# A change to a kernel

A Trainium2 kernel in Tile for eight cores. Each change is traced through the code before it is run; then its result is given, and at the end why.

## The inputs

From the reference program:

~~~python
D_MODEL = 1024
BATCH = 1
SEQ = 256
DEPTH = 2
D_MIX = D_MODEL
GROUP_W = D_MIX // 4
MLA_HEADS = 4
MLA_NOPE = 64
MLA_ROPE = 32
MLA_V = GROUP_W // MLA_HEADS
MLA_Q_LORA = 192
MLA_KV_LORA = 128
ML_HEADS = 4
ML_DH = GROUP_W // ML_HEADS
ML_CHUNK = 64
SC_CH = GROUP_W
SC_WIDTH = 3
DF_HEADS = 4
DF_V = GROUP_W // DF_HEADS
DF_DK = DF_V // 2
Q_BLOCK = 128
ROPE_THETA = 10000.0
N_EXPERTS = 16
N_GROUPS = 4
E_PER_GROUP = N_EXPERTS // N_GROUPS
TOPK_GROUPS = 1
TOP_K = 2
D_EXPERT = 256
DN_ALPHA = (2 * DEPTH) ** 0.25
DN_BETA = (8 * DEPTH) ** -0.25
LN_EPS = 1e-5
RMS_EPS = 1e-6
IN_SIZES = (
    MLA_Q_LORA, MLA_KV_LORA, MLA_ROPE,
    GROUP_W, GROUP_W, GROUP_W, ML_HEADS, ML_HEADS, GROUP_W,
    SC_CH, SC_CH, SC_CH,
    2 * DF_HEADS * DF_DK, 2 * DF_HEADS * DF_DK, DF_HEADS * DF_V,
)
IN_COLS = sum(IN_SIZES)
kernel_name = "hybrid_mla_mlstm_conv_diffattn_grouped_moe"
_drawn_inputs = setup_float32
def setup_float32(seed: int = 0) -> dict:
    key = jax.random.key(0)
    ks = iter(jax.random.split(key, 32))
    f32 = jnp.float32
    L = DEPTH
    def nrm(shape, scale):
        return jax.random.normal(next(ks), shape, f32) * scale
    def gain(shape):
        return 1.0 + nrm(shape, 0.02)
    return {
        "x": nrm((BATCH, SEQ, D_MODEL), 1.0),
        "c": nrm((BATCH, D_MODEL), 1.0),
        "w_ada": nrm((L, D_MODEL, 6 * D_MODEL), 0.5 * D_MODEL ** -0.5),
        "b_ada": nrm((L, 6 * D_MODEL), 0.02),
        "w_in": nrm((L, D_MODEL, IN_COLS), D_MODEL ** -0.5),
        "mla_g_q": gain((L, MLA_Q_LORA)),
        "mla_g_kv": gain((L, MLA_KV_LORA)),
        "mla_w_uq": nrm((L, MLA_Q_LORA, MLA_HEADS * (MLA_NOPE + MLA_ROPE)), MLA_Q_LORA ** -0.5),
        "mla_w_ukv": nrm((L, MLA_KV_LORA, MLA_HEADS * (MLA_NOPE + MLA_V)), MLA_KV_LORA ** -0.5),
        "ml_b_i": nrm((L, ML_HEADS), 0.1),
        "ml_b_f": jnp.linspace(3.0, 6.0, ML_HEADS, dtype=f32)[None, :] + nrm((L, ML_HEADS), 0.1),
        "sc_w": nrm((L, SC_WIDTH, SC_CH), SC_WIDTH ** -0.5),
        "df_lq1": nrm((L, DF_DK), 0.1),
        "df_lk1": nrm((L, DF_DK), 0.1),
        "df_lq2": nrm((L, DF_DK), 0.1),
        "df_lk2": nrm((L, DF_DK), 0.1),
        "df_g": gain((L, DF_V)),
        "w_out": nrm((L, D_MIX, D_MODEL), DN_BETA * D_MIX ** -0.5),
        "ln1_g": gain((L, D_MODEL)),
        "ln1_b": nrm((L, D_MODEL), 0.02),
        "w_router": nrm((D_MODEL, N_EXPERTS), D_MODEL ** -0.5),
        "b_router": nrm((N_EXPERTS,), 0.01),
        "w1": nrm((L, N_EXPERTS, D_MODEL, D_EXPERT), D_MODEL ** -0.5),
        "w3": nrm((L, N_EXPERTS, D_MODEL, D_EXPERT), D_MODEL ** -0.5),
        "w2": nrm((L, N_EXPERTS, D_EXPERT, D_MODEL), DN_BETA * D_EXPERT ** -0.5),
        "ln2_g": gain((L, D_MODEL)),
        "ln2_b": nrm((L, D_MODEL), 0.02),
    }
def setup_float32(seed=0):
    import zlib
    import numpy as np
    out = dict(_drawn_inputs(seed))
    spreads = {}
    factors = {'mla_g_q': 8.0,
     'mla_g_kv': 8.0,
     'mla_w_uq': 2.813,
     'ml_b_i': 3.382,
     'df_lq1': 5.457,
     'df_lk1': 4.554,
     'df_lq2': 8.0,
     'df_lk2': 6.02,
     'df_g': 8.0}
    for name, (base, spread) in spreads.items():
        noise = np.random.default_rng([zlib.crc32(name.encode()), seed]).standard_normal(out[name].shape)
        drawn = base * np.exp(spread * noise) if base else spread * noise
        out[name] = __import__('jax').numpy.asarray(drawn.astype(out[name].dtype))
    for name, factor in factors.items():
        out[name] = (out[name] * factor).astype(out[name].dtype)
    return out
def setup_inputs():
    return {k: jnp.asarray(v).astype(jnp.bfloat16) for k, v in setup_float32(0).items()}
~~~

## The kernel

This version passes the check below. Parts that the changes do not touch are left out, as marked.

~~~python
import math
import ml_dtypes
import numpy as np
from concourse import mybir
import concourse.bass as bass
AF = mybir.ActivationFunctionType
ALU = mybir.AluOpType
AX = mybir.AxisListType
BF = mybir.dt.bfloat16
F32 = mybir.dt.float32
HF = mybir.dt.float16
ALLC = ("core_a", "core_b", "hbm")
G8 = [list(range(8))]
L = 2
# ... lines 15 to 19 left out
MK, CC, DK, DKR, MQ, CH, MO, CB = 384, 448, 512, 576, 640, 704, 768, 832
DQ, DQR, MV, DV, GI, GF, NW = 896, 960, 1024, 1088, 1152, 1153, 1154
# ... lines 22 to 30 left out
    ident = np.eye(128, dtype=np.float32)
    perm = r ^ 16
    tri = (r[:, None] <= r[None, :]).astype(np.float32)
    full = np.where(r < 64, r, perm % 64)
# ... lines 35 to 65 left out
def kernel(tc, ins, outs):
    nc = tc.nc
    V, A, P, PE = nc.vector, nc.scalar, nc.gpsimd, nc.tensor
    pid = nc.partition_id()
    hh = pid // 2
    ss = pid % 2
# ... lines 72 to 83 left out
    ):
        def C(shape, dt, name):
            return cst.tile(shape, dt, name=name, tag=name)
        def W(shape, dt, name):
            return wts.tile(shape, dt, name=name, tag=name)
        def T(shape, dt, name, tag=None):
            return act.tile(shape, dt, name=name, tag=tag or name)
        def PS(name, dt=F32, shape=None):
            return psp.tile(shape or [128, 512], dt, name=name, tag="ps")
        def mm(out, lhsT, rhs, start, stop):
            return PE.matmul(out, lhsT=lhsT, rhs=rhs, start=start, stop=stop)
        def allgather(out, inp, pat, sizes=None):
            with tc.collective(replica_groups=G8, shared_outs=[out], sems=1) as cc:
                (r,) = cc.sems
                inc = cc.remote_dma_broadcast_einops(out, inp, remote_sem=r, repeat=pat, sizes=sizes)
                cc.wait_inc(r, inc, acquire=[out])
        def alltoall(out, inp, pat):
            with tc.collective(replica_groups=G8, shared_outs=[out], sems=1) as cc:
                (r,) = cc.sems
                inc = cc.remote_dma_broadcast_einops(out, inp, remote_sem=r, rearrange=pat)
                cc.wait_inc(r, inc, acquire=[out])
        NS = mybir.DependencyInfo(mybir.DependencyClass.NoSync, mybir.DependencyReason.DATA)
        SY = mybir.DependencyInfo(mybir.DependencyClass.Sync, mybir.DependencyReason.DATA)
        def after(later, earlier, info=None):
            tc.add_manual_dep(later.ins, earlier.ins.name, info or NS, reason="order")
# ... lines 109 to 119 left out
        gate_on = [None]
# ... lines 121 to 127 left out
        D = GD
        D2 = nc.scalar.dma_start
        cT = C([128, 8], BF, "cT")
        D(out=cT[:], in_=ins["c"].rearrange("b (k p) -> p (b k)", p=128), allow_slow_non_contiguous=True)
# ... lines 132 to 147 stand in the diff
        xin = C([32, 1024], BF, "xin")
        for s in range(2):
            D2(out=xin[16 * s : 16 * s + 16, :], in_=ins["x"][0, bass.ds(pid * 16 + 128 * s, 16), :])
        cb = C([128, 512], BF, "cb")
# ... lines 152 to 158 stand in the diff
        gif = [W([128, 8, 8], BF, f"gif{l}") for l in range(L)]
        def load_wi(l, d, part):
            src = ins["w_in"][l].rearrange("(k p) c -> p k c", p=128)
            def seg(dst, n, off):
                d(out=wi[l][:, :, dst : dst + n], in_=src[:, :, off], allow_slow_non_contiguous=True)
            hd = lambda base: bass.ds(hh * 64 + base, 64)
            if part == 0:
                seg(AKV, 128, slice(192, 320))
            if part == 1:
                seg(MV, 64, hd(864))
            if part == 2:
                seg(AQ, 192, slice(0, 192))
                seg(AKR, 32, slice(320, 352))
            if part == 4:
                seg(DV, 64, hd(2664))
                d(out=gif[l][:], in_=src[:, :, 1120:1128], allow_slow_non_contiguous=True)
            if part == 5:
                seg(DK, 64, hd(2408))
            if part == 6:
                seg(DQ, 64, hd(2152))
            if part == 7:
                seg(MK, 64, hd(608))
                seg(CC, 64, hd(1640))
            if part == 3:
                seg(MQ, 64, hd(352))
                seg(CH, 64, hd(1896))
                seg(CB, 64, hd(1384))
                seg(MO, 64, hd(1128))
# ... lines 187 to 189 left out
        def load_mla(l, d):
            d(out=wuq[l][:, 0, 0:96], in_=ins["mla_w_uq"][l, 0:128, bass.ds(hh * 96, 96)])
            d(out=wuq[l][0:64, 1, 0:96], in_=ins["mla_w_uq"][l, 128:192, bass.ds(hh * 96, 96)])
            d(out=wuk[l][:, 0:64], in_=ins["mla_w_ukv"][l, :, bass.ds(hh * 128, 64)])
            d(out=wuv[l][:, 64:128], in_=ins["mla_w_ukv"][l, :, bass.ds(hh * 128 + 64, 64)])
# ... lines 195 to 217 left out
        wr = C([128, 8, 16], BF, "wr")
        wrf = C([128, 8, 16], F32, "wrf")
        def load_mid(d):
# ... lines 221 to 227 stand in the diff
            d(out=mlb[:, :, 1:2], in_=ins["ml_b_f"][:, bass.ds(hh, 1)].unsqueeze(0).to_broadcast([128, 2, 1]), allow_slow_non_contiguous=True)
        def load_rope(d):
            d(out=cf[:], in_=cf_d[:, :])
            d(out=cb[:], in_=cb_d[:, 128:640])
        def load_own(d):
# ... lines 233 to 239 stand in the diff
        def load_last(d):
            d(out=brt[:], in_=ins["b_router"][:].unsqueeze(0).to_broadcast([128, 16]))
            d(out=wr[:], in_=ins["w_router"].rearrange("(k p) e -> p k e", p=128))
        lnW = [None, None]
# ... lines 244 to 251 stand in the diff
                li_ = P.tensor_tensor(lp[:, i], dfl[:, 2 * i, :].rearrange("p (l c) -> p l c", l=2), dfl[:, 2 * i + 1, :].rearrange("p (l c) -> p l c", l=2), ALU.mult)
            ls = C([128, 4], F32, "ls")
            ls_i = V.tensor_reduce(ls[:].rearrange("p (i l) -> p i l", i=2), lp[:], AX.X, ALU.add)
# ... lines 255 to 263 left out
        def load_wo(l, d):
            for j, half, base in ((0, 0, 256), (0, 1, 0), (1, 0, 768), (1, 1, 512)):
                d(
                    out=wo[l][64 * half : 64 * half + 64].rearrange("p (h j) c -> p h j c", j=2)[:, :, j, :],
                    in_=ins["w_out"][l, base : base + 256, :].rearrange("(h p) c -> p h c", p=64),
# ... lines 269 to 279 stand in the diff
        for i, n in enumerate(["df_lq1", "df_lk1", "df_lq2", "df_lk2"]):
            P.dma_start(out=dfl[:, i, :], in_=ins[n].rearrange("l c -> (l c)").unsqueeze(0).to_broadcast([128, 64]))
        P.dma_start(out=stg[0:2, 0:64], in_=ins["df_g"][:, :])
        P.dma_start(out=stg[2:8, 64:128], in_=ins["sc_w"].rearrange("l j c -> (l j) c")[:, bass.ds(hh * 64, 64)])
# ... lines 284 to 302 left out
        def warm(n):
            for _ in range(n):
                mm(pwt[:], onesB[:], wz[:], True, True)
# ... lines 306 to 310 left out
        caf = C([128, 8], F32, "caf")
        V.tensor_tensor(caf[:], cr[:], cT[:], ALU.mult)
# ... lines 313 to 355 stand in the diff
            if vlast[0] is not None:
                after(i, vlast[0])
            vlast[0] = i
            return i
        def fill(n=99):
            for _ in range(n):
                if lazy:
                    chain(lazy.pop(0)())
        def wide16(eng, col, name, prev=None):
            t = C([128, 8, 32], HF, name)
            i = (A.copy if eng == "A" else P.tensor_copy)(t[:], wide(col))
            if prev is not None:
                after(i, prev)
            return t
# ... lines 370 to 373 left out
        def ln_stats(zh, zq, before=0, behind=0):
            warm(before)
            ps = PS("lnps")
# ... lines 377 to 382 left out
        def ln_var(ps):
            m2 = T([128, 32], F32, "m2")
            A.activation(m2[:], ps[:, 0:32], AF.Square)
            return m2
        def ln_rs(ps, m2, half):
            var = T([128, 32], F32, "var")
            chain(V.tensor_tensor(var[:], ps[:, 32:64], m2[:], ALU.subtract))
            lv = T([128, 32], F32, "lv")
            actf(lv[:], var[:], AF.Ln, bias=epsln[:])
            rs16 = T([128, 32], HF, "rs16")
            if half:
                actf(rs16[:], lv[:], AF.Exp, scale=-0.5)
# ... lines 395 to 416 stand in the diff
        def exact_ln(zz, g, b, out):
            def queue(mb, rs):
                zc = T([128, 8, 32], F32, "zc")
                zg = T([128, 8, 32], F32, "zg")
                t = T([128, 8, 32], F32, "aff")
                lazy.append(lambda: V.tensor_tensor(zc[:], zz[:], tokens(mb[:]), ALU.subtract))
                lazy.append(lambda: V.tensor_tensor(zg[:], zc[:], wide(g), ALU.mult))
                lazy.append(lambda: V.tensor_tensor(t[:], zg[:], tokens(rs[:]), ALU.mult))
                lazy.append(lambda: V.tensor_tensor(out[:], t[:], wide(b), ALU.add))
            return queue
# ... lines 427 to 430 left out
        pca = C([128, 2], F32, "pca")
        start = tc.manual_schedule(engines={mybir.EngineType.PE})
        start.__enter__()
        def bias0():
# ... lines 435 to 441 stand in the diff
        zh = T([128, 8, 32], HF, "zh")
        zq = T([128, 8, 32], BF, "zq")
        xpv = xps[:, 0:256].rearrange("p (k t) -> p k t", k=8)
        vlast[0] = oi
        chain(V.tensor_copy(zh[:], xpv))
        square(zh, zq, 0, 8)
        zz = T([128, 8, 32], F32, "zzu", "zzA")
        lazy.append(lambda: V.tensor_copy(zz[:], xpv))
        start.__exit__(None, None, None)
        gate_on[0] = oi
# ... lines 452 to 455 left out
        cc0 = tc.collective(replica_groups=G8, shared_outs=[full0[:], u_first[:]], sems=2)
        c0 = cc0.__enter__()
        inc0 = c0.remote_dma_broadcast_einops(full0[:], own0[:], remote_sem=c0.sems[0], repeat="R p f -> S p R f")
        c0.wait_inc(c0.sems[0], inc0, acquire=[full0[:]])
        pcb = C([128, 16], F32, "pcb")
# ... lines 461 to 463 left out
        for l in range(L):
            uo = T([128, 8, 32], HF, "uo")
            uf = T([128, 8, 32], F32, "uf")
            if l == 0:
                ps = ln_stats(zh, zq, 0, 4)
                fill(1)
                m2 = ln_var(ps)
                mb = T([128, 32], F32, "mb", "mb0")
                chain(V.tensor_copy(mb[:], ps[:, 0:32]))
                _, rs = ln_rs(ps, m2, False)
# ... lines 474 to 476 left out
                chain(V.tensor_tensor(zn[:], zc[:], tokens(rs[:]), ALU.mult))
                zs = T([128, 8, 32], F32, "aff")
                chain(V.scalar_tensor_tensor(zs[:], wide(flat0[:, 8:16]), 1.0, zn[:], ALU.add, ALU.mult))
# ... lines 480 to 486 stand in the diff
                load_wi(0, D, 5)
# ... lines 488 to 495 stand in the diff
            u = u_first if l == 0 else T([128, 8, 8, 32], HF, "u", "ubig")
            uflat, uoflat = u[:].rearrange("p r k t -> p r (k t)"), uo[:].rearrange("p k t -> p (k t)")
            if l == 0:
                inc0 = c0.remote_dma_broadcast_einops(uflat, uoflat, remote_sem=c0.sems[1], repeat="R p f -> S p R f")
                c0.wait_inc(c0.sems[1], inc0, acquire=[u[:]])
# ... lines 501 to 506 left out
            if l == 1:
                after(A.copy(wi[l][:, :, AKRR : AKRR + 32], wi[l][:, :, AKR : AKR + 32]), lnexp[0])
                copies(lnexp[0])
# ... lines 510 to 531 stand in the diff
            sqh_i = A.activation(sqh[:, 0, :], pa[:, 0:96], AF.Square)
            sqd_i = V.tensor_tensor(sqh[:, 1, :], sqa[:], sqh[:, 0, :], ALU.subtract)
            ssa = PS("ssa")
            for q in range(2):
                mm(ssa[:, 0:32], onesB[:], sqh[:, q, 0:32], q == 0, q == 1)
            for q in range(2):
# ... lines 538 to 544 stand in the diff
            rsa = T([128, 64], F32, "rsa")
            rsa_i = actf(rsa[:], lna[:], AF.Exp, scale=-0.5)
            ko = T([128, 3, 32], F32, "ko")
# ... lines 548 to 561 stand in the diff
            kx = T([128, 2, 3, 32], HF, "kx")
            chain(V.tensor_copy(kx[:, 0], ko[:]))
            gate_on_ko = gate_on[0] = chain(V.tensor_tensor(kx[:, 1], ko[:], kx[:, 0], ALU.subtract))
            if l == 0:
                queues = [[], []]
                load_mla(0, lambda **k: queues[0].append(k))
                load_wi(0, lambda **k: queues[1].append(k), 7)
# ... lines 569 to 583 stand in the diff
                late_params(ul_i, sqh_i, gate_on_ko)
                copies(rsa_i)
            def kall(i, q):
# ... lines 587 to 619 stand in the diff
            fa = T([128, 2], F32, "fa")
            A.activation(fa[:], icf[:, :, 1], AF.Abs)
# ... lines 622 to 631 left out
            V.tensor_copy(hl[:, 0, 0, :], icf[:, :, 0])
# ... lines 633 to 644 stand in the diff
            for t in range(2):
# ... lines 646 to 768 left out
            sxp = PS("sxp")
            for t in range(2):
# ... lines 771 to 776 stand in the diff
            A.activation(sqF[0:64, :], ofp[0:64, 0:128], AF.Square)
            vps = PS("vps")
# ... lines 779 to 808 left out
            aps = PS("aps")
            for t in range(2):
# ... lines 811 to 818 stand in the diff
            y_done.append(A.copy(yv(64, 0), s8(ops[64:128, 0:128])))
# ... lines 820 to 824 left out
            after(V.scalar_tensor_tensor(c2[64:128, :], uc[64:128, 1:129], pd[64:128, 3 + 3 * l : 4 + 3 * l], c1[64:128, :], ALU.mult, ALU.add), am_i)
# ... lines 826 to 845 stand in the diff
                for hj in range(8):
# ... lines 847 to 852 left out
                        hj == 7,
# ... lines 854 to 864 stand in the diff
            hw = lambda col: col.unsqueeze(2).to_broadcast([128, 4, 32])
            vlast[0] = None
            for i in range(2):
                hs = slice(4 * i, 4 * i + 4)
                chain(V.tensor_tensor(gm[:, hs, :], mxps[i][:, 0:128].rearrange("p (k t) -> p k t", k=4), hw(mrest[2][:, hs]), ALU.mult))
# ... lines 870 to 899 stand in the diff
            rtp = PS("rtp")
            for k in range(8):
# ... lines 902 to 907 stand in the diff
            lg = T([32, 16], F32, "lg")
# ... lines 909 to 952 left out
            for e in range(2):
                for f in range(2):
                    hps_ = [PS("hp"), PS("hp")]
                    for q, w in ((0, w1), (1, w3)):
                        for k in range(8):
# ... lines 958 to 969 stand in the diff
                    last_silu = actf(si[:], hps_[0][:, 0:256], AF.Silu)
# ... lines 971 to 989 left out
            for dd in range(4):
# ... lines 991 to 995 left out
                for i in range(2):
                    c = 64 * (dd % 2) + 32 * i
                    dst = fo[dd // 2][:, :, c : c + 32]
                    srcv = op[i][:, 0:256].rearrange("p (s t) -> p s t", s=8)
# ... lines 1000 to 1011 stand in the diff
                    mm(rp[i][:, 0:128], ident, fr[i][:, r, 0:128], r == 0, r == 7)
            full1 = C([128, 8, 6], F32, "mfull1") if l == 0 else None
            with tc.collective(replica_groups=G8, shared_outs=[f[:] for f in fr + [full1] if f is not None], sems=3 - l) as cc:
                inc = [cc.remote_dma_broadcast_einops(fr[i][:], fo[i][:], remote_sem=cc.sems[i], rearrange="R p S f -> S p R f") for i in range(2)]
# ... lines 1016 to 1023 stand in the diff
            reduce(1)
            zh = T([128, 8, 32], HF, "zh")
            zq = T([128, 8, 32], BF, "zq")
            vlast[0] = None
            for i in range(2):
                hs = slice(4 * i, 4 * i + 4)
# ... lines 1030 to 1036 stand in the diff
                    lazy.append(lambda hs=hs, i=i: V.scalar_tensor_tensor(zz3[:, hs, :], zz2[:, hs, :], ALPHA, rp[i][:, 0:128].rearrange("p (k t) -> p k t", k=4), ALU.mult, ALU.add))
# ... lines 1038 to 1045 stand in the diff
            else:
                zz = T([128, 8, 32], BF, "zzu1", "zzO")
                ln_half(zh, zq, fnW[l][0], fnW[l][1], zz[:], None)
# ... lines 1049 to 1063 stand in the diff
~~~

## The check

Each version is built for the chip and then run in the instruction-level simulator with its race detector on. The run must end, and the outputs must be finite and agree with the reference within bounds. A version can fail by a data race, a semaphore race, a deadlock, NaN or inf, wrong values, a read of memory that it has not written, or a refusal by the build. The simulator fills memory that was never written with NaN and refuses most reads of bytes that still belong to an earlier tile. Tile gives a tile its slot at its first write; tiles of one tag take their slots in the order in which the code first writes them, while other ready work may be reordered; a deadlock over slots is found when the kernel is built. The race detector takes semaphore waits and drains, with what follows from them, as order. Queue order serves between TensorE's matmuls and transposes, except in the row-tile case below; on another engine it does not order a compute instruction's write after an earlier compute instruction's read, whatever the distance. It also counts as data races, when nothing orders them, two engines on one PSUM bank and 32-partition quadrant, reads included; two matmuls from different row tiles of one tiling mode into one bank and quadrant; and two Pool instructions in which different Q7 cores both read or both write the same 16 partitions, the cores being counted from each operand's start partition. A wait on an engine's compute instruction covers its earlier compute instructions. Most reads of SBUF or PSUM bytes last written under another tensor's name are refused, padding included.

## Change 1, to the kernel above

~~~diff
--- before.py
+++ after.py
@@ -132,16 +132,15 @@
         identt = C([128, 128], BF, "identt")
         D(out=identt[:], in_=cb_d[:, 0:128])
         ident = identt[:]
-        wada = [
-            (wts.tile([128, 8, 256], BF, name=f"wada{l}", tag="wada"), wts.tile([128, 8, 512], BF, name=f"wadb{l}", tag="wadb")) for l in range(L)
-        ]
-        def load_ada(l, part, d):
-            n = 256 if part == 0 else 512
-            base = 256 * part if l == 1 else 2048 * part
-            step = 768 if l == 1 else n
+        wada = [wts.tile([128, 8, 256], BF, name="wada0", tag="wada")] + [wts.tile([128, 8, 768], BF, name="wada1", tag="wada1")]
+        wadk = W([128, 4096], BF, "wadk")
+        def load_ada(l, d):
             src = ins["w_ada"][l].rearrange("(k p) c -> p k c", p=128)
-            d(out=wada[l][part][:], in_=src[:, :, bass.ds(pid * step + base, n)])
-        load_ada(0, 0, D)
+            n = 768 if l == 1 else 256
+            d(out=wada[l][:], in_=src[:, :, bass.ds(pid * n, n)])
+        def load_adk(j, n, d):
+            d(out=wadk[:, 1024 * (j - 2) : 1024 * (j - 2 + n)], in_=ins["w_ada"][0, bass.ds(pid * 128, 128), 1024 * j : 1024 * (j + n)])
+        load_ada(0, D)
         bad = ins["b_ada"].rearrange("l (g c) -> l g c", c=128)
         stga = C([2, 128], BF, "stga")
         D(out=stga[:], in_=bad[0, bass.ds(pid * 2, 2), :])
@@ -152,7 +151,7 @@
         selF = [cb[:, 0:128], cb[:, 128:256]]
         stgb = C([16, 128], BF, "stgb")
         V.memset(stgb[:], 0.0)
-        stgc = C([64, 128], BF, "stgc")
+        stgc = C([96, 128], BF, "stgc")
         stg = C([8, 128], BF, "stg")
         V.memset(stg[:], 0.0)
         wi = [wts.tile([128, 8, NW], BF, name=f"wi{l}", tag="wi") for l in range(L)]
@@ -221,7 +220,6 @@
             d(out=stgb[0:2, :], in_=ins["mla_g_q"][:, 0:128])
             d(out=stgb[2:4, 0:64], in_=ins["mla_g_q"][:, 128:192])
             d(out=stgb[4:6, :], in_=ins["mla_g_kv"][:, :])
-            d(out=stgb[6:10, :], in_=bad[0, bass.ds(pid * 4 + 16, 4), :])
             d(out=stgb[10:16, :], in_=bad[1, bass.ds(pid * 6, 6), :])
             d(out=town[:], in_=to_d[bass.ds(pid, 1), :, :].rearrange("o p c -> (o p) c"))
             d(out=mlb[:, :, 0:1], in_=ins["ml_b_i"][:, bass.ds(hh, 1)].unsqueeze(0).to_broadcast([128, 2, 1]), allow_slow_non_contiguous=True)
@@ -233,7 +231,7 @@
             d(out=cs[:], in_=cs_d[bass.ds(ss, 1), :, :].rearrange("o p c -> (o p) c"))
         def load_mask(d):
             d(out=mk[:], in_=mk_d[bass.ds(ss, 1), :, :].rearrange("o p c -> (o p) c"))
-        pc = C([128, 64], F32, "pc")
+        pc = C([128, 96], F32, "pc")
         pd = C([128, 8], F32, "pd")
         neglam = C([128, 2], F32, "neglam")
         gdf = C([128, 2], F32, "gdf")
@@ -244,8 +242,8 @@
         fnW = [None, None]
         def ln_params():
             pp = PS("pp2", BF, [128, 1024])
-            PE.transpose(pp[:, 0:64], stgc[:], ident[0:64, 0:64])
-            after(V.tensor_copy(pc[:], pp[:, 0:64]), y_done_v[0])
+            PE.transpose(pp[:, 0:96], stgc[:], ident[0:96, 0:96])
+            after(V.tensor_copy(pc[:], pp[:, 0:96]), y_done_v[0])
         def late_params(prev, aprev, last):
             lp = C([128, 2, 2, 32], F32, "lp")
             for i in range(2):
@@ -269,11 +267,10 @@
                 )
         w1 = [W([128, 2, 8, 256], BF, f"w1_{l}") for l in range(L)]
         w3 = [W([128, 2, 8, 256], BF, f"w3_{l}") for l in range(L)]
-        w2 = [W([128, 2, 2, 1024], BF, f"w2_{l}") for l in range(L)]
-        def load_up(l, d):
-            for e in range(2):
-                d(out=w1[l][:, e], in_=ins["w1"][l, e].rearrange("(k p) f -> p k f", p=128))
-                d(out=w3[l][:, e], in_=ins["w3"][l, e].rearrange("(k p) f -> p k f", p=128))
+        w2 = [wts.tile([128, 2, 2, 1024], BF, name=f"w2_{l}", tag="w2") for l in range(L)]
+        def load_up(l, e, d):
+            d(out=w1[l][:, e], in_=ins["w1"][l, e].rearrange("(k p) f -> p k f", p=128))
+            d(out=w3[l][:, e], in_=ins["w3"][l, e].rearrange("(k p) f -> p k f", p=128))
         def load_down(l, d):
             for e in range(2):
                 d(out=w2[l][:, e], in_=ins["w2"][l, e].rearrange("(t p) c -> p t c", p=128))
@@ -313,43 +310,47 @@
         ca = C([128, 8, 2], HF, "ca")
         V.tensor_copy(ca[:, :, 0], caf[:])
         V.tensor_tensor(ca[:, :, 1], caf[:], ca[:, :, 0], ALU.subtract)
+        cak = C([128, 2], HF, "cak")
+        V.tensor_copy(cak[:].unsqueeze(1), ca[:, bass.ds(pid, 1), :])
         def wide(col):
             return col.unsqueeze(2).to_broadcast([128, 8, 32])
         lnexp = [None]
         y_done_v = [None]
-        def mods_own(l, parts, tag, mid=None):
-            n = sum((2, 4)[q] for q in parts)
+        def mods_own(chunks, bias, tag, mid=None):
+            n = len(chunks)
             own = C([128, n], F32, f"mown{tag}")
             ps = PS(f"mps{tag}")
-            i = 0
-            for q in parts:
-                for c in range((2, 4)[q]):
-                    for k in range(8):
-                        mm(ps[:, 2 * i : 2 * i + 2], wada[l][q][:, k, 128 * c : 128 * c + 128], ca[:, k, :], k == 0, k == 7)
-                    i += 1
+            for i, (w, c) in enumerate(chunks):
+                for k in range(8):
+                    mm(ps[:, 2 * i : 2 * i + 2], w[:, k, 128 * c : 128 * c + 128], ca[:, k, :], k == 0, k == 7)
             if mid:
                 mid()
             V.tensor_reduce(own[:], ps[:, 0 : 2 * n].rearrange("p (j i) -> p j i", i=2), AX.X, ALU.add)
-            bias = pca[:] if tag == "0a" else pcb[:, 6:10] if l == 0 else pcb[:, 10:16]
             oi = V.tensor_tensor(own[:], own[:], bias, ALU.add)
             return own, oi
+        def mods_part(j, n, tag):
+            ps = PS(f"mks{tag}")
+            for i in range(8 * n):
+                c = 1024 * (j - 2) + 128 * i
+                mm(ps[:, 2 * i : 2 * i + 2], wadk[:, c : c + 128], cak[:], True, True)
+            own = C([128, 8 * n], F32, f"mpart{tag}")
+            return own, V.tensor_reduce(own[:], ps[:, 0 : 16 * n].rearrange("p (j i) -> p j i", i=2), AX.X, ALU.add)
+        def mods_sum(parts, j, n, tag):
+            full = C([128, 8 * n], F32, f"mfull{tag}")
+            V.tensor_reduce(full[:], parts.rearrange("p r j -> p j r"), AX.X, ALU.add)
+            V.tensor_tensor(full[:], full[:], pc[:, 64 + 8 * (j - 2) : 64 + 8 * (j - 2 + n)], ALU.add)
+            return [full[:, 8 * i : 8 * i + 8] for i in range(n)]
         def mods_pack(dst, own, n):
             V.tensor_copy(dst[:, :, 0:n], own[:].unsqueeze(1).to_broadcast([128, 8, n]))
             return V.tensor_tensor(dst[:, :, n : 2 * n], own[:].unsqueeze(1).to_broadcast([128, 8, n]), dst[:, :, 0:n], ALU.subtract)
-        def mods_full(full, js, tag):
-            flat = full[:].rearrange("p r i -> p (r i)")
-            m = {j: flat[:, 8 * i : 8 * i + 8] for i, j in enumerate(js)}
-            for j in (1, 4):
-                if j in m:
-                    one = C([128, 8], F32, f"one{j}{tag}")
-                    V.tensor_scalar(one[:], m[j], 1.0, None, ALU.add)
-                    m[j] = one[:]
-            return m
-        def mods_unpack(src, js, tag):
-            n = len(js)
-            full = C([128, 8, n], F32, f"mfull{tag}")
-            V.tensor_tensor(full[:], src[:, :, 0:n], src[:, :, n : 2 * n], ALU.add)
-            return mods_full(full, js, tag)
+        def plus_one(col, name):
+            one = C([128, 8], F32, name)
+            P.tensor_scalar(one[:], col, 1.0, None, ALU.add)
+            return one[:]
+        def wide_plus_one(col, name):
+            t = C([128, 8, 32], HF, name)
+            P.tensor_scalar(t[:], wide(col), 1.0, None, ALU.add)
+            return t
         lazy = []
         vlast = [None]
         def chain(i):
@@ -395,22 +396,21 @@
             rs = T([128, 32], F32, "rs")
             lnexp[0] = actf(rs[:], lv[:], AF.Exp, scale=-0.5)
             return rs16, rs
-        def ln_half(zh, zq, gW, bW, out16, exact, before=0, behind=0):
+        def ln_half(zh, zq, gW, bW, out16, exact, before=0, behind=0, fills=1):
             ps = ln_stats(zh, zq, before, behind)
-            fill(1)
+            fill(fills)
             m2 = ln_var(ps)
+            rs16, rs = ln_rs(ps, m2, True)
             mb16 = T([128, 32], HF, "mb16")
             chain(V.tensor_copy(mb16[:], ps[:, 0:32]))
             zc16 = T([128, 8, 32], HF, "zc16")
             chain(V.tensor_tensor(zc16[:], zh[:], tokens(mb16[:]), ALU.subtract))
-            rs16, rs = ln_rs(ps, m2, True)
             zg16 = T([128, 8, 32], HF, "zg16")
             chain(V.tensor_tensor(zg16[:], zc16[:], gW[:], ALU.mult))
             if exact is not None:
                 mb = T([128, 32], F32, "mb", f"mb{len(lazy) % 2}")
                 chain(V.tensor_copy(mb[:], ps[:, 0:32]))
                 exact(mb, rs)
-                fill(1)
             t16 = T([128, 8, 32], HF, "t16")
             chain(V.tensor_tensor(t16[:], zg16[:], tokens(rs16[:]), ALU.mult))
             return chain(V.tensor_tensor(out16, t16[:], bW[:], ALU.add))
@@ -435,7 +435,7 @@
             pps = PS("pps", BF, [128, 1024])
             PE.transpose(pps[:, 0:2], stga[:], ident[0:2, 0:2])
             V.tensor_copy(pca[:], pps[:, 0:2])
-        own0, oi = mods_own(0, [0], "0a", bias0)
+        own0, oi = mods_own([(wada[0], 0), (wada[0], 1)], pca[:], "0a", bias0)
         xps = PS("xps", BF, [128, 1024])
         for k in range(8):
             PE.transpose(xps[:, 32 * k : 32 * k + 32], xin[:, 128 * k : 128 * k + 128], ident[0:32, 0:32])
@@ -480,7 +480,7 @@
                 hi_i = chain(V.tensor_tensor(uo[:], zs[:], wide(flat0[:, 0:8]), ALU.add))
                 lazy.append(lambda: V.tensor_tensor(uf[:], zs[:], wide(flat0[:, 0:8]), ALU.add))
             else:
-                hi_i = ln_half(zh, zq, scW, shW, uo[:], exact_ln(zz, u_sc, u_sh, uf), 0, 8)
+                hi_i = ln_half(zh, zq, scW, shW, uo[:], exact_ln(zz, u_sc, u_sh, uf), 0, 8, 2)
             gate_on[0] = hi_i
             if l == 0:
                 load_wi(0, D, 4)
@@ -488,8 +488,6 @@
                 load_rope(D)
                 load_wi(0, D, 6)
                 load_own(D)
-            else:
-                load_wi(1, D, 3)
             ul = T([128, 8, 32], HF, "ul")
             fill()
             ul_i = chain(V.tensor_tensor(ul[:], uf[:], uo[:], ALU.subtract))
@@ -510,22 +508,65 @@
             else:
                 after(V.tensor_copy(wi[l][:, :, AKRR : AKRR + 32], wi[l][:, :, AKR : AKR + 32]), hi_i)
             pu, pl = PS("pa"), PS("pa")
-            for dst, uu in ((pu, uo), (pl, ul)):
+            def low_rank(dst, uu):
                 for i, c0 in enumerate((AKV, AQ, AQ1)):
                     for k in range(8):
                         mm(dst[:, 32 * i : 32 * i + 32], wi[l][:, k, c0 : c0 + 128], uu[:, k, :], k == 0, k == 7)
+            low_rank(pu, uo)
             pas = T([128, 96], F32, "pas")
             A.copy(pas[:], pu[:, 0:96])
+            ut = T([128, 8, 256], HF, "ut", "utbig")
+            uq = T([128, 8, 128], HF, "uq")
+            def token_copies():
+                for t in range(2):
+                    chain(
+                        V.tensor_copy(
+                            ut[:, :, 128 * t : 128 * t + 128].rearrange("p k (r a) -> p k r a", r=8),
+                            u[:].rearrange("p r k t -> p k r t")[:, :, :, 16 * t : 16 * t + 16],
+                        )
+                    )
+            def query_copy():
+                chain(
+                    V.tensor_copy(
+                        uq[:].rearrange("p k (r a) -> p k r a", r=8),
+                        u[:].rearrange("p r k t -> p k r t")[:, :, :, bass.ds(ss * 16, 16)],
+                    )
+                )
+            def utok(k, t):
+                return ut[:, k, 128 * t : 128 * t + 128]
+            def uall(k):
+                return u[:, :, k, :].rearrange("p r (s a) -> p s r a", s=2)
+            def projT(out, c0):
+                for k in range(8):
+                    mm(out, wi[l][:, k, c0 : c0 + 128], uall(k), k == 0, k == 7)
+            def projQ(out, c0):
+                for k in range(8):
+                    mm(out, wi[l][:, k, c0 : c0 + 128], uq[:, k, :], k == 0, k == 7)
+            pv, p3, pqd = PS("pv"), PS("p3"), PS("pqd")
+            def values():
+                for t in range(2):
+                    for k in range(8):
+                        mm(pv[:, 130 * t : 130 * t + 130], utok(k, t), wi[l][:, k, MV : MV + 130], k == 0, k == 7)
+            vlast[0] = ul_i
+            if l == 1:
+                for i in range(2):
+                    chain(V.tensor_copy(wi[l][:, :, GI + i : GI + i + 1], gif[l][:, :, bass.ds(hh + 4 * i, 1)]))
+                token_copies()
+                query_copy()
+                values()
+            low_rank(pl, ul)
             pa = T([128, 96], F32, "pa")
-            pa_i = V.tensor_tensor(pa[:], pas[:], pl[:, 0:96], ALU.add)
-            after(pa_i, ul_i)
+            pa_i = chain(V.tensor_tensor(pa[:], pas[:], pl[:, 0:96], ALU.add))
             if l == 0:
                 ppb = PS("ppb", BF, [128, 1024])
                 PE.transpose(ppb[:, 0:16], stgb[:], ident[0:16, 0:16])
                 PE.transpose(ppb[:, 16:24], stg[:], ident[0:8, 0:8])
                 after(V.tensor_copy(pcb[:], ppb[:, 0:16]), pa_i)
                 after(V.tensor_copy(pd[:], ppb[:, 16:24]), pa_i)
-            warm(3)
+            if l == 0:
+                warm(3)
+            else:
+                projT(p3[:, 0:256], DK)
             sqa = T([128, 96], F32, "sqa")
             sqh = T([128, 2, 96], BF, "sqh")
             A.activation(sqa[:], pa[:, 0:96], AF.Square)
@@ -538,7 +579,10 @@
                 mm(ssa[:, 32:64], onesB[:], sqh[:, q, 32:64], q == 0, False)
             for q in range(2):
                 mm(ssa[:, 32:64], onesH[:], sqh[:, q, 64:96], False, q == 1)
-            warm(2 if l else 4)
+            if l == 0:
+                warm(4)
+            else:
+                projQ(pqd[:, 0:128], DQ)
             lna = T([128, 64], F32, "lna")
             actf(lna[:, 0:32], ssa[:, 0:32], AF.Ln, bias=epsr[:], scale=1.0 / 128.0)
             actf(lna[:, 32:64], ssa[:, 32:64], AF.Ln, bias=epsr[:], scale=1.0 / 192.0)
@@ -548,14 +592,8 @@
             vlast[0] = None
             chain(sqd_i)
             chain(V.tensor_tensor(ko[64:128, 2, :], pa[64:128, 64:96], town[64:128, :], ALU.mult))
-            ut = T([128, 8, 256], HF, "ut", "utbig")
-            for t in range(2):
-                ut_i = chain(
-                    V.tensor_copy(
-                        ut[:, :, 128 * t : 128 * t + 128].rearrange("p k (r a) -> p k r a", r=8),
-                        u[:].rearrange("p r k t -> p k r t")[:, :, :, 16 * t : 16 * t + 16],
-                    )
-                )
+            if l == 0:
+                token_copies()
             chain(V.scalar_tensor_tensor(ko[:, 0, :], pa[:, 0:32], pcb[:, 4 + l : 5 + l], rsa[:, 0:32], ALU.mult, ALU.mult))
             chain(V.scalar_tensor_tensor(ko[:, 1, :], pa[:, 32:64], pcb[:, l : 1 + l], rsa[:, 32:64], ALU.mult, ALU.mult))
             chain(V.scalar_tensor_tensor(ko[0:64, 2, :], pa[0:64, 64:96], pcb[0:64, 2 + l : 3 + l], rsa[0:64, 32:64], ALU.mult, ALU.mult))
@@ -569,15 +607,15 @@
                 load_mask(lambda **k: queues[1].append(k))
                 load_wi(0, lambda **k: queues[1].append(k), 3)
                 for i, n in enumerate(["ln1_g", "ln1_b", "ln2_g", "ln2_b"]):
+                    if i == 0:
+                        queues[0].append(dict(out=stgc[64:96, :], in_=bad[0, 16:48, :]))
                     queues[0].append(dict(out=stgc[16 * i : 16 * i + 16, :], in_=ins[n].rearrange("l (k c) -> (l k) c", c=128)))
-                for i in range(10):
+                for i in range(12):
                     for q in queues:
                         if i < len(q):
                             D(**q[i])
-                load_ada(0, 1, D)
+                load_adk(2, 1, D)
             load_wo(l, D)
-            if l == 0:
-                load_last(D)
             ka = T([128, 8, 2, 3, 32], HF, "ka")
             allgather(ka[:].rearrange("p r q i t -> p r (q i t)"), kx[:].rearrange("p q i t -> p (q i t)"), "R p f -> S p R f")
             if l == 0:
@@ -587,33 +625,18 @@
                 return ka[:, :, q, i, :].rearrange("p r (s a) -> p s r a", s=2)
             def kown(i, q):
                 return ka[:, :, q, i, bass.ds(ss * 16, 16)]
-            def uall(k):
-                return u[:, :, k, :].rearrange("p r (s a) -> p s r a", s=2)
-            for i in range(2):
-                after(V.tensor_copy(wi[l][:, :, GI + i : GI + i + 1], gif[l][:, :, bass.ds(hh + 4 * i, 1)]), ut_i if l == 0 else hi_i)
-            uq = T([128, 8, 128], HF, "uq")
-            V.tensor_copy(
-                uq[:].rearrange("p k (r a) -> p k r a", r=8),
-                u[:].rearrange("p r k t -> p k r t")[:, :, :, bass.ds(ss * 16, 16)],
-            )
-            def utok(k, t):
-                return ut[:, k, 128 * t : 128 * t + 128]
-            def projT(out, c0):
-                for k in range(8):
-                    mm(out, wi[l][:, k, c0 : c0 + 128], uall(k), k == 0, k == 7)
-            def projQ(out, c0):
-                for k in range(8):
-                    mm(out, wi[l][:, k, c0 : c0 + 128], uq[:, k, :], k == 0, k == 7)
-            yT = T([128, 8, 40], HF, "yT")
+            if l == 0:
+                for i in range(2):
+                    chain(V.tensor_copy(wi[l][:, :, GI + i : GI + i + 1], gif[l][:, :, bass.ds(hh + 4 * i, 1)]))
+                query_copy()
+            yT = T([128, 8, 48], HF, "yT")
             y_done = []
             def yv(lo, j):
                 return yT[lo : lo + 64, :, 16 * j : 16 * j + 16]
             def s8(ap):
                 return ap.rearrange("p (s a) -> p s a", a=16)
-            pv = PS("pv")
-            for t in range(2):
-                for k in range(8):
-                    mm(pv[:, 130 * t : 130 * t + 130], utok(k, t), wi[l][:, k, MV : MV + 130], k == 0, k == 7)
+            if l == 0:
+                values()
             pvv = pv[:, 0:260].rearrange("p (t c) -> p t c", t=2)
             icf = T([128, 2, 2], F32, "icf")
             V.tensor_tensor(icf[:], pvv[:, :, 128:130], mlb[:, l, :].unsqueeze(1).to_broadcast([128, 2, 2]), ALU.add)
@@ -633,12 +656,12 @@
             V.tensor_tensor(hl[:, 0, 1, :], icf[:, :, 0], hl[:, 0, 0, :], ALU.subtract)
             V.tensor_copy(hl[:, 1, 0, :], lf[:])
             V.tensor_tensor(hl[:, 1, 1, :], lf[:], hl[:, 1, 0, :], ALU.subtract)
-            p3 = PS("p3")
-            projT(p3[:, 0:256], DK)
+            if l == 0:
+                projT(p3[:, 0:256], DK)
             k3 = T([128, 256], HF, "k3")
             V.tensor_tensor(k3[:], p3[:, 0:256], TK3, ALU.mult)
-            pqd = PS("pqd")
-            projQ(pqd[:, 0:128], DQ)
+            if l == 0:
+                projQ(pqd[:, 0:128], DQ)
             qd = T([128, 128], HF, "qd")
             V.tensor_tensor(qd[:], pqd[:, 0:128], TQF, ALU.mult)
             rps = PS("rps")
@@ -771,6 +794,9 @@
                 mm(sxp[:, 128 * t : 128 * t + 128], k1[:, 128 * t : 128 * t + 128], q16[:], True, True)
             if l == 0:
                 conv_inputs()
+            if l == 0:
+                own2, _ = mods_part(2, 1, "2")
+                y_done.append(mods_pack(yT[:, :, 32:48], own2, 8))
             ofp = PS("ofp")
             for t in range(2):
                 mm(ofp[:, 0:128], vt[:, t, 64:192], af[:, 128 * t : 128 * t + 128], t == 0, t == 1)
@@ -811,8 +837,6 @@
                 mm(aps[:, 128 * t : 128 * t + 128], pm[:, 128 * t : 128 * t + 128], dg[:], True, True)
             am = T([128, 256], HF, "am")
             am_i = V.tensor_copy(am[:], aps[:, 0:256])
-            if l == 0:
-                own0b, _ = mods_own(0, [1], "0b")
             ops = PS("ops")
             for t in range(2):
                 mm(ops[:, 0:128], vm[:, t, :], am[:, 128 * t : 128 * t + 128], t == 0, t == 1)
@@ -826,20 +850,34 @@
             c3 = T([128, 128], F32, "c3")
             V.scalar_tensor_tensor(c3[64:128, :], uc[64:128, 0:128], pd[64:128, 2 + 3 * l : 3 + 3 * l], c2[64:128, :], ALU.mult, ALU.add)
             P.tensor_tensor(yv(64, 1), s8(c3[64:128, :]), s8(cbt[64:128, :]), ALU.mult)
-            if l == 0:
-                y_done.append(mods_pack(yT[:, :, 32:40], own0b, 4))
+            gate_on[0] = y_done
+            ny = 48 if l == 0 else 32
+            yR = T([128, 8, ny], HF, f"yR{l}", "yR")
+            alltoall(yR[:], yT[:, :, 0:ny], "R p S f -> S p R f")
+            if l == 0:
+                y_done_v[0] = y_done[2]
+                ln_params()
+                load_adk(3, 2, D)
+                load_last(D)
+                load_up(0, 0, D)
+                load_adk(5, 1, D)
+                m2p = C([128, 8, 8], F32, "m2p")
+                V.tensor_tensor(m2p[:], yR[:, :, 32:40], yR[:, :, 40:48], ALU.add)
+                mrest = {2: mods_sum(m2p[:], 2, 1, "2")[0]}
             else:
                 mrest = m1
-            gate_on[0] = y_done
-            ny = 40 if l == 0 else 32
-            yR = T([128, 8, ny], HF, f"yR{l}", "yR")
-            alltoall(yR[:], yT[:, :, 0:ny], "R p S f -> S p R f")
-            if l == 0:
-                mrest = mods_unpack(yR[:, :, 32:40], [2, 3, 4, 5], "0b")
             warm(5)
-            if l == 0:
-                y_done_v[0] = y_done[1]
-                ln_params()
+            full34 = C([128, 8, 16], F32, "mgot34")
+            full5 = C([128, 8, 8], F32, "mgot5")
+            u2 = T([128, 8, 8, 32], HF, "u2", "ubig")
+            if l == 0:
+                ccu = tc.collective(replica_groups=G8, shared_outs=[full34[:], u2[:], full5[:]], sems=3)
+            else:
+                ccu = tc.collective(replica_groups=G8, shared_outs=[u2[:]], sems=1)
+            cu = ccu.__enter__()
+            def gather(i, out, inp):
+                inc = cu.remote_dma_broadcast_einops(out, inp, remote_sem=cu.sems[i], repeat="R p f -> S p R f")
+                cu.wait_inc(cu.sems[i], inc, acquire=[out])
             mxps = [PS("mxp"), PS("mxp")]
             for dt in range(8):
                 mxp = mxps[dt // 4][:, 32 * (dt % 4) : 32 * (dt % 4) + 32]
@@ -854,11 +892,11 @@
                     )
                     if dt == 0 and hj == 0:
                         gate_on[0] = mx0 = mx_i
-                        load_up(l, D)
-            if l == 0:
-                after(A.copy(wrf[:], wr[:]), y_done[0])
+                        if l == 1:
+                            load_up(1, 0, D)
+                            load_up(1, 1, D)
+            if l == 0:
                 lnW[0] = [wide16("A", pc[:, 16 * i : 16 * i + 8], f"lnW0{i}", mx0) for i in (0, 1)]
-                m4W, m3W = wide16("P", mrest[4], "m4W", mx0), wide16("P", mrest[3], "m3W", mx0)
             gm = T([128, 8, 32], F32, "gm")
             zh = T([128, 8, 32], HF, "zh")
             zq = T([128, 8, 32], BF, "zq")
@@ -870,30 +908,36 @@
                 chain(V.scalar_tensor_tensor(zh[:, hs, :], zz[:, hs, :], ALPHA, gm[:, hs, :], ALU.mult, ALU.add))
                 square(zh, zq, 4 * i, 4 * i + 4)
             zz1 = T([128, 8, 32], F32, "zz1", "zzB")
-            wm = [T([128, 8, 16], F32, f"wm{i}") for i in range(2)]
-            wx = [T([128, 16], F32, f"wx{i}") for i in range(2)]
-            for i, j in ((0, 4), (1, 3)):
-                w_i = P.tensor_tensor(wm[i][:], wrf[:], mrest[j].unsqueeze(2).to_broadcast([128, 8, 16]), ALU.mult)
-                after(w_i, mx0)
             zz2 = T([128, 8, 32], F32, "zz2", "zzC")
             lazy.append(lambda: V.scalar_tensor_tensor(zz1[:], zz[:], ALPHA, gm[:], ALU.mult, ALU.add))
             zh2 = T([128, 8, 32], HF, "zh2")
             zq2 = T([128, 8, 32], BF, "zq2")
-            ln_half(zh, zq, lnW[l][0], lnW[l][1], zh2[:], exact_ln(zz1, pc[:, 8 * l : 8 * l + 8], pc[:, 16 + 8 * l : 24 + 8 * l], zz2), 3, 6)
+            ln_half(zh, zq, lnW[l][0], lnW[l][1], zh2[:], exact_ln(zz1, pc[:, 8 * l : 8 * l + 8], pc[:, 16 + 8 * l : 24 + 8 * l], zz2), 1, 1 if l == 0 else 4)
             square(zh2, zq2, 0, 8)
+            if l == 0:
+                own34, _ = mods_part(3, 2, "34")
+                gather(0, full34[:], own34[:])
+                m3, m4 = mods_sum(full34[:], 3, 2, "34")
+                mrest.update({3: m3, 4: plus_one(m4, "one4")})
+                m4W, m3W = wide_plus_one(m4, "m4W"), wide16("P", m3, "m3W")
+                after(A.copy(wrf[:], wr[:]), lnexp[0])
+                warm(2)
+            wm = [T([128, 8, 16], F32, f"wm{i}") for i in range(2)]
+            for i, j in ((0, 4), (1, 3)):
+                P.tensor_tensor(wm[i][:], wrf[:], mrest[j].unsqueeze(2).to_broadcast([128, 8, 16]), ALU.mult)
+            u2o = T([128, 8, 32], HF, "u2o")
+            row = []
+            gate_on[0] = u2_i = ln_half(zh2, zq2, m4W, m3W, u2o[:], lambda mb, rs: row.extend((mb, rs)), 0, 2, 2)
+            fill()
             wsp = PS("wsp")
             for i in range(2):
                 for k in range(8):
                     mm(wsp[0:32, 16 * i : 16 * i + 16], onesF[:, 0:32], wm[i][:, k, :], k == 0, k == 7)
             wsum = T([32, 32], F32, "wsum")
             A.copy(wsum[:], wsp[0:32, 0:32])
-            u2o = T([128, 8, 32], HF, "u2o")
-            row = []
-            gate_on[0] = u2_i = ln_half(zh2, zq2, m4W, m3W, u2o[:], lambda mb, rs: row.extend((mb, rs)), 0, 6)
-            fill()
+            warm(1)
             tab[0] = table(SILU, lnexp[0])
-            u2 = T([128, 8, 8, 32], HF, "u2", "ubig")
-            allgather(u2[:].rearrange("p r k t -> p r (k t)"), u2o[:].rearrange("p k t -> p (k t)"), "R p f -> S p R f")
+            gather(1 - l, u2[:].rearrange("p r k t -> p r (k t)"), u2o[:].rearrange("p k t -> p (k t)"))
             fnW[l] = [wide16("P", pc[:, 32 + 16 * i + 8 * l : 40 + 16 * i + 8 * l], f"fnW{l}{i}", u2_i) for i in (0, 1)]
             if l == 0:
                 lnW[1] = [wide16("P", pc[:, 16 * i + 8 : 16 * i + 16], f"lnW1{i}", u2_i) for i in (0, 1)]
@@ -902,6 +946,11 @@
                 mm(rtp[0:32, 0:16], zz2[:, k, :], wm[0][:, k, :], k == 0, k == 7)
             for i in range(2):
                 mm(rtp[0:32, 16 + i : 17 + i], row[i][0:1, :], onesF[0:1, 0:1], True, True)
+            if l == 0:
+                own5, _ = mods_part(5, 1, "5")
+                gather(2, full5[:], own5[:])
+                mrest[5] = mods_sum(full5[:], 5, 1, "5")[0]
+            ccu.__exit__(None, None, None)
             warm(2)
             rcol = T([32, 2], F32, "rcol")
             V.tensor_copy(rcol[:], rtp[0:32, 16:18])
@@ -958,12 +1007,17 @@
                             hp_i = mm(hps_[q][:, 0:256], w[l][:, e, k, 128 * f : 128 * f + 128], u2[:, :, k, :], k == 0, k == 7)
                             if e == 0 and f == 0 and q == 0 and k == 0:
                                 gate_on[0] = hp_i
+                                if l == 0:
+                                    load_up(0, 1, D)
                                 load_down(l, D)
                                 if l == 0:
-                                    load_ada(1, 0, D)
-                            if l == 0 and e == 1 and f == 1 and q == 0 and k == 0:
+                                    load_ada(1, D)
+                            if l == 0 and e == 1 and f == 0 and q == 0 and k == 0:
                                 gate_on[0] = hp_i
-                                load_ada(1, 1, D)
+                                load_wi(1, D, 0)
+                                load_wi(1, D, 2)
+                                for i in (4, 1, 5):
+                                    load_wi(1, D, i)
                     if e == 0 and f == 1:
                         gates_out()
                     si = T([128, 256], HF, f"si{e}{f}", f"si{f}")
@@ -1000,12 +1054,6 @@
                     m5 = mrest[5][:, 2 * dd + i : 2 * dd + i + 1]
                     fo_done.append(A.activation(dst, srcv, AF.Copy, scale=m5) if i else V.tensor_scalar(dst, srcv, m5, None, ALU.mult))
             gate_on[0] = fo_done[6:]
-            if l == 0:
-                load_wi(1, D, 0)
-                load_wi(1, D, 2)
-                load_mla(1, D)
-                for i in (1, 4, 5, 6, 7):
-                    load_wi(1, D, i)
             rp = [PS("rp"), PS("rp")]
             def reduce(i):
                 for r in range(8):
@@ -1016,8 +1064,13 @@
                 for i in range(2):
                     cc.wait_inc(cc.sems[i], inc[i], acquire=[fr[i][:]])
                 if l == 0:
-                    own1, _ = mods_own(1, [0, 1], "1")
+                    own1, own1_i = mods_own([(wada[1], c) for c in range(6)], pcb[:, 10:16], "1")
                     warm(3)
+                    gate_on[0] = own1_i
+                    load_wi(1, D, 6)
+                    load_wi(1, D, 7)
+                    load_wi(1, D, 3)
+                    load_mla(1, D)
                     inc = cc.remote_dma_broadcast_einops(full1[:], own1[:], remote_sem=cc.sems[2], repeat="R p f -> S p R f")
                     cc.wait_inc(cc.sems[2], inc, acquire=[full1[:]])
             reduce(0)
@@ -1030,7 +1083,8 @@
                 chain(V.scalar_tensor_tensor(zh[:, hs, :], zz2[:, hs, :], ALPHA, rp[i][:, 0:128].rearrange("p (k t) -> p k t", k=4), ALU.mult, ALU.add))
                 square(zh, zq, 4 * i, 4 * i + 4)
             if l == 0:
-                m1 = mods_full(full1, [0, 1, 2, 3, 4, 5], "1")
+                flat1 = full1[:].rearrange("p r i -> p (r i)")
+                m1 = {j: flat1[:, 8 * j : 8 * j + 8] for j in range(6)}
                 zz3 = T([128, 8, 32], F32, "zz3", "zzB")
                 for i in range(2):
                     hs = slice(4 * i, 4 * i + 4)
@@ -1038,8 +1092,9 @@
                 zz = T([128, 8, 32], F32, "zzu0", "zzA")
                 zhx = T([128, 8, 32], HF, "zh2")
                 zqx = T([128, 8, 32], BF, "zq2")
-                lx = ln_half(zh, zq, fnW[l][0], fnW[l][1], zhx[:], exact_ln(zz3, pc[:, 32:40], pc[:, 48:56], zz), 3, 6)
-                scW, shW = wide16("P", m1[1], "scW"), wide16("P", m1[0], "shW")
+                lx = ln_half(zh, zq, fnW[l][0], fnW[l][1], zhx[:], exact_ln(zz3, pc[:, 32:40], pc[:, 48:56], zz), 0, 4, 2)
+                scW, shW = wide_plus_one(m1[1], "scW"), wide16("P", m1[0], "shW")
+                m1[1], m1[4] = plus_one(m1[1], "one11"), plus_one(m1[4], "one41")
                 m4W, m3W = wide16("P", m1[4], "m4W1", lx), wide16("P", m1[3], "m3W1", lx)
                 square(zhx, zqx, 0, 8)
                 zh, zq = zhx, zqx
@@ -1049,15 +1104,21 @@
             if l == 0:
                 u_sh, u_sc = m1[0], m1[1]
         pe_order.__exit__(None, None, None)
-        xo = T([32, 1024], BF, "xo")
+        xo = T([32, 2, 512], BF, "xo")
         for q in range(2):
             ops2 = PS("ops2", BF, [128, 1024])
             for k in range(4):
                 PE.transpose(ops2[0:32, 128 * k : 128 * k + 128], zz[:, 4 * q + k, :], ident)
             if q == 0:
-                V.tensor_copy(xo[:, 0:512], ops2[0:32, 0:512])
+                V.tensor_copy(xo[:, 0, :], ops2[0:32, 0:512])
             else:
-                A.copy(xo[:, 512:1024], ops2[0:32, 0:512])
-        fin = T([128, 2, 1024], BF, "fin")
-        allgather(fin[:], xo[:], "R (s a) f -> S (R a) s f", {"s": 2})
-        nc.sync.dma_start(out=outs[0].rearrange("b (s p) d -> p (b s) d", s=2), in_=fin[:])
+                A.copy(xo[:, 1, :], ops2[0:32, 0:512])
+        fin = [T([128, 2, 512], BF, f"fin{q}") for q in range(2)]
+        with tc.collective(replica_groups=G8, shared_outs=[fin[0][:], fin[1][:]], sems=2) as cc:
+            inc = [
+                cc.remote_dma_broadcast_einops(fin[q][:], xo[:, q, :], remote_sem=cc.sems[q], repeat="R (s a) f -> S (R a) s f", sizes={"s": 2})
+                for q in range(2)
+            ]
+            for q in range(2):
+                cc.wait_inc(cc.sems[q], inc[q], acquire=[fin[q][:]])
+                nc.sync.dma_start(out=outs[0].rearrange("b (s p) d -> p (b s) d", s=2)[:, :, 512 * q : 512 * q + 512], in_=fin[q][:])
~~~

### Trace

1. The diff, hunk by hunk.
   - `wada` becomes two single tiles (256 and 768 columns). `wadk` [128, 4096] and `load_adk` are new.
   - `stgc` grows to 96 rows and `pc` to 96 columns. The `stgb[6:10]` load goes.
   - `w2` takes a shared tag. `load_up` is split per expert.
   - `cak`, `mods_part`, `mods_sum`, `plus_one` and `wide_plus_one` are new.
   - `ln_half` moves `ln_rs` earlier, drops one `fill(1)` and gains `fills`.
   - Low-rank, value and K/Q projections are reordered for layer 1 (`pv`, `p3`, `pqd`).
   - The queue loop runs 12. `load_last` moves. `yT` is 48 wide.
   - One collective `ccu` carries `full34`, `u2`, `full5`.
   - Layer 1 weight loads move. `fin` splits in two with two semaphores.

2. Modulation algebra, rows. `load_adk` fetches rows `bass.ds(pid * 128, 128)`. `cT` uses "(k p)", so `ca[:, pid, :]` holds exactly those rows, and `cak` copies it as [128, 1, 2] on VectorE. `mods_part` multiplies a bf16 stationary by an fp16 moving operand, the pair that `wada` and `ca` had. Each product is `True, True` on its own two columns, so clearing the bank's bits loses nothing: nothing accumulates there, and the Trainium skill's PSUM page says that a first matmul clears bits, not data.

3. Modulation algebra, columns.
   - j=2, n=1: `wadk` 0:1024. j=3, n=2: 1024:3072. j=5, n=1: 3072:4096. The loads `(2,1)`, `(3,2)`, `(5,1)` cover these exactly, each traced before its `mods_part`.
   - Bias: `bad[0, 16:48, :]` goes to `stgc[64:96]`, so row 64 is group 16, which is column 2048, j=2. `pc[:, 64 + 8 * (j - 2) ...]` gives 64:72, 72:88, 88:96. These agree.
   - Reduction: "p r j -> p j r" sums the eight ranks into [128, 8n] fp32. `m3, m4` are the first and second 8 columns, matching i=0..7 and 8..15.

4. Is the bias DMA ever issued? `queues[0]` holds the four printed `load_mla` entries, one bias entry and four gains, 9 in all; `queues[1]` holds 2+1+4=7. If `load_mla` has unseen entries, the old bound of 10 leaves at most 11 after one addition. `range(12)` covers both.

5. Does the dropped `stgb[6:10]` leave NaN rows for the 16-row transpose? `V.memset(stgb[:], 0.0)` writes them, and only `pcb` columns 0:6 and 10:16 are used now.

6. The chunk j=2 through all-to-all. `mods_pack(yT[:, :, 32:48], own2, 8)` writes high halves 32:40 and low halves 40:48 for all eight destinations. `yv` uses columns 0:32. The receiver adds `yR[:, :, 32:40]` and `40:48` into `m2p` [128, 8, 8]. In layer 1 only 0:32 is sent. `y_done_v[0] = y_done[2]`: the new VectorE entry precedes ones appended later. The old index 1 served an order edge for a VectorE copy, and index 2 is that shifted entry, the ScalarE `A.copy` into `yv(64, 0)`.

7. Plus-one handling. Layer 0: `wide_plus_one(m4)` and `plus_one(m4)` both start from raw `m4`. Layer 1: `scW` uses raw `m1[1]`, then `m1[1], m1[4]` are replaced, and `m4W1` and `u_sc` read the replaced values. No double addition. All are SBUF operands starting at partition 0 on GpSimd, so Q7 core ownership matches and no PSUM is touched.

8. `ccu`. Layer 0 has sems 0, 1, 2 used by `gather(0)`, `gather(1 - l)`, `gather(2)`; layer 1 has one sem and `gather(0)`. Each semaphore has one increment stream and one wait. Could early entry let a peer write `u2` over a live `u` (tag "ubig")? The printed uses of `u` (`ut`, `uq`, `projT`) precede `ccu` in the code, as does the all-to-all, and `u2` is a declared shared output whose slot needs those readers released. `full34` and `full5` of layer 1 are never written, so they claim no slot.

9. Can `ccu` lock up across cores? `own34` needs `load_adk(3, 2)`, gated by `y_done`, and PE work already issued. `m4W` needs `full34`. `u2o` needs `m4W`. `own5` needs only its DMA and PE order after `rtp`. No gather needs a later gather's data, so no cycle is seen. `ccu.__exit__` precedes the `fr` collective.

10. Lazy queue and small tiles. Layer 0: `fill(1)` takes `zz1`, length 0, `mb0`; four lambdas are added. Second `ln_half`: `fill(2)` takes `zc` and `zg`, length 2, `mb0` again. Is the earlier `mb` still needed? Only `zc` reads it, and that has just been issued.
    - `rs`: the pending `t` still reads the old one when the new `rs` is traced. With a single slot the new write waits for `t`, which `fill()` chains after the `out16` add. That add needs only `rs16`, written before `rs` on ScalarE. No cycle.
    - End of layer 0: `fill(2)` takes both `zz3` halves, four are added. Layer 1: `fill(2)` takes `zc`, `zg`; the queue then runs `t`, `zz`, then the four for `uf`, which read `zz` after it is written. The `A.copy` behind `lnexp[0]` waits for `t`, which needs no PE work that waits for this copy.

11. Layer 1 projections. PE order is `pu`, `pv`, `pl`, `p3`, `ssa`, `pqd`. `values()` reads `MV : MV + 130`, columns 1024..1153: MV, DV, GI, GF. Parts 1 and 4 and the GI copies precede it. The VectorE chain is `ul_i`, GI copies, token copies, query copy, `pa_i`; none needs a PE result that sits behind `values()`. The held tiles are `pv`, `p3`, `pqd`, with `pl` and `ssa` released by `pa` and `lna`. The bank count is in a left-out line; at most five of these are live together. In layer 0 their first writes stay late.

12. Weights. For layer 1, parts 0, 2, 4, 1, 5 go inside the experts and 6, 7, 3 plus `load_mla` in the `fr` collective: all eight parts. `load_up(0, 1)` is traced at the first e=0 matmul, before any e=1 read, and writes only the `[:, 1]` half. `w2_1` is written in layer 1 after `w2_0` has been read. `load_last` still precedes the `wrf` copy.

13. Output. `xo[:, q, :]` is [32, 512], `fin[q]` [128, 2, 512], with separate semaphores. Each store follows its own `wait_inc` and covers 512 disjoint columns. The two `ops2` tiles are separate banks.

14. Space. With one buffer per tag the weights grow by 12288 - 8192 = 4096 bytes per partition, plus about 1.5 KiB of small tiles. The pool declarations are left out, so no total can be formed.

15. Weighing. No certain fault was found. The riskiest new access is the early claim of `u2` in the "ubig" slot while peers may write it; the declaration `shared_outs=[full34[:], u2[:], full5[:]]`, traced after the printed readers of `u`, closes it. The residual risks are SBUF space and PSUM slots around the new `mks2`. The forecast is a pass.

Verdict before the run: it passes the check (chance of passing: 82 in 100).

### Result

The version passed the check.

## Why change 1 passed

A near version read memory that it had not written, or went out of bounds:

~~~text
concourse.bass_interp.WorkerFailure: Worker process crashed during simulation: 1 (exit code 1), 2 (exit code 1), 3 (exit code 1), 4 (exit code 1), 5 (exit code 1), 7 (exit code 1)
Worker 1 raised RuntimeError: Attempt to read data for sbuf tensor pc_163 (id: 36) accessed memory that's uninitialized
(The other workers' errors are in this exception's `raised`, and on stderr.)
~~~

From that version to this one:

~~~diff
--- before.py
+++ after.py
@@ -856,4 +856,6 @@
             alltoall(yR[:], yT[:, :, 0:ny], "R p S f -> S p R f")
             if l == 0:
+                y_done_v[0] = y_done[2]
+                ln_params()
                 load_adk(3, 2, D)
                 load_last(D)
@@ -866,7 +868,4 @@
                 mrest = m1
             warm(5)
-            if l == 0:
-                y_done_v[0] = y_done[2]
-                ln_params()
             full34 = C([128, 8, 16], F32, "mgot34")
             full5 = C([128, 8, 8], F32, "mgot5")
~~~

The easiest place to break is the first read of `pc`. `mods_sum` adds `pc[:, 64 + 8 * (j - 2) : 64 + 8 * (j - 2 + n)]`, which for j=2 is columns 64:72. The only printed write of `pc` is `V.tensor_copy(pc[:], pp[:, 0:96])` in `ln_params()`.

This version sets `y_done_v[0] = y_done[2]` and calls `ln_params()` directly after `alltoall`, ahead of `mrest = {2: mods_sum(m2p[:], 2, 1, "2")[0]}`. The write is therefore traced first, and Tile records the read as dependent on it. The later reads, for j=3, 4 and 5 and for the gains, follow too.

The near version calls `ln_params()` only after `warm(5)`, below the `mods_sum` call. Its read then had no earlier write to depend on. The message names `pc_163` as uninitialized SBUF; it names no instruction, but the two versions differ only in where `ln_params()` and the assignment to `y_done_v[0]` stand, and between those two places the bias add in `mods_sum` is the only read of `pc`. Tile takes dependencies from the order of the code: a read waits for the writes traced before it, so a read traced before the first write waits for none and finds unwritten bytes.

The trace in hindsight. One clause of step 11 is false: it says that nothing in the VectorE chain needs a PE result behind `values()`, but `pa_i` reads `pl`, and `low_rank(pl, ul)` follows `values()` in the code. No cycle results, because `pa_i` comes after the copies that `values()` reads. The gap that matters is an omission. Step 3 showed that `pc[:, 64:72]` holds the j=2 bias and that each `load_adk` precedes its `mods_part`, but it did not ask whether `pc` is written before `mods_sum` reads it. Step 6 handled `y_done_v[0] = y_done[2]` only as an order edge, and step 15 named `u2` as the riskiest access instead.

Steps 4, 6, 11 and 14 rested partly on left-out lines: queue entries, the entries of `y_done`, the bank count and the pools. The pass settles for the check the doubts about SBUF space, PSUM slots and the early entry of `ccu`; it shows nothing about a chip, which was not run.

To carry over. When a change makes an existing parameter tile serve a new, earlier reader, find the call that first writes that tile and check that it is traced before the new read, not only that the column indices agree.
